# A change to a kernel

A Trainium2 kernel in raw Bass. Each change is traced through the code before it is run; then its result is given, and at the end why.

## The inputs

From the reference program:

~~~python
D_MODEL = 1024
BATCH = 1
SEQ = 256
DEPTH = 2
HEAD_DIM = 64
ROPE_THETA = 10000.0
A_Q_HEADS = 8
A_KV_HEADS = 2
A_WINDOW = 128
A_BLOCK = 128
B_Q_HEADS = 8
B_Q_RANK = 256
B_IDX_HEADS = 8
B_IDX_DIM = HEAD_DIM
B_TOPK_MAX = 256
B_QBLOCK = 128
C_HEADS = 16
C_BLOCK = 256
C_TOPK = 3
C_QCHUNK = 16
D_FF = 4 * D_MODEL
N_EVEN = (DEPTH + 1) // 2
N_ODD = DEPTH // 2
DN_ALPHA = (2 * DEPTH) ** 0.25
DN_BETA = (8 * DEPTH) ** -0.25
LN_EPS = 1e-5
RMS_EPS = 1e-6
AB_WIDTHS = (A_Q_HEADS * HEAD_DIM, A_KV_HEADS * HEAD_DIM, A_KV_HEADS * HEAD_DIM,
             B_Q_RANK, HEAD_DIM, HEAD_DIM, B_IDX_DIM, B_IDX_HEADS)
AB_IN_WIDTH = sum(AB_WIDTHS)
AB_MIX_WIDTH = (A_Q_HEADS + B_Q_HEADS) * HEAD_DIM
C_WIDTH = C_HEADS * HEAD_DIM
GRID_W = 64
NUM_MIXERS = 2
MIX_WIDTH = D_MODEL
A_HEADS = MIX_WIDTH // HEAD_DIM
A_WIN_ROWS = 8
A_WIN_COLS = 16
B_Q_HEADS_2 = MIX_WIDTH // HEAD_DIM
B_KV_HEADS = 4
B_QBLK = 128
ROPE_SECTION = HEAD_DIM // 2
PLE_DIM = 256
NORM_EPS = 1e-6
def setup_inputs(seed=0):
    out = dict(first_inputs(seed))
    for name, value in second_inputs(seed + 1).items():
        if name != "x":
            out[name + "_2"] = value
    return out
def setup_inputs(seed=0):
    import zlib
    import numpy as np
    out = dict(_drawn_inputs(seed))
    spreads = {}
    factors = {'ab_q_norm': 8.0,
     'ab_sinks': 8.0,
     'norm_g_2': 3.835,
     'a_rpb_2': 6.535,
     'b_q_norm_2': 8.0,
     'b_k_norm_2': 8.0,
     'ple_norm_g_2': 4.694}
    for name, (base, spread) in spreads.items():
        noise = np.random.default_rng([zlib.crc32(name.encode()), seed]).standard_normal(out[name].shape)
        drawn = base * np.exp(spread * noise) if base else spread * noise
        out[name] = __import__('jax').numpy.asarray(drawn.astype(out[name].dtype))
    for name, factor in factors.items():
        out[name] = (out[name] * factor).astype(out[name].dtype)
    return out
~~~

## The kernel

This version passes the check below. Parts that the changes do not touch are left out, as marked.

~~~python
from contextlib import ExitStack
import numpy as np
import concourse.bass as bass
from concourse import mybir
F32 = mybir.dt.float32
F32R = mybir.dt.float32r
BF16 = mybir.dt.bfloat16
I32 = mybir.dt.int32
U32 = mybir.dt.uint32
ALU = mybir.AluOpType
ACT = mybir.ActivationFunctionType
AX = mybir.AxisListType.X
P = 128
S = 256
T = S // P
D = 1024
KD = D // P
HD = 64
# ... lines 19 to 23 left out
SCALE = HD ** -0.5
# ... lines 25 to 27 left out
IW_SCALE = 8 ** -0.5 * HD ** -0.5
# ... lines 29 to 43 left out
TURNED_OUT = ("window", "sparse", "causal")
# ... lines 45 to 54 left out
N_VEC_A = 104
VEC_B = {"ln_g": 0, "ln_b": 32, "norm_g": 64, "ple_g": 80, "q_norm": 96}
N_VEC_B = 98
# ... lines 58 to 84 left out
def make_plan(R):
    plan, tiles = [], []
    count = {"split": 0, "ada": 0, "sums": 0, "product": 0, "job": 0, "rows": 0, "cut": 0, "pair": 0, "index": 0, "gated": 0, "ssq": 0, "high": 0, "x": 0, "half": 0}
# ... lines 88 to 94 left out
    def tick(name, n=1):
        count[name] += n
        return count[name]
    def rows():
        return tick("rows")
    def add(kind, **k):
        plan.append({"kind": kind, **k})
        return plan[-1]
    def banks(pairs=None):
        if pairs is None:
            b = 2 * (pair[0] % 2)
            pair[0] += 1
            pairs = (b, b + 1)
# ... lines 108 to 119 left out
    def job(kind, pairs=None, **k):
        return add(kind, banks=banks(pairs), job=tick("job"), **k)
    def linear(w, c0, width, kc, lhs, end, between=None):
        return linears([(w, c0, width, kc, lhs, end)], between)[0]
    def opened(w, c0, width, kc, lhs, end, pairs=None):
        held, own = [], {}
        step = min(4, kc)
        v = w.rearrange("(k p) n -> p k n", p=P)
        def emit(h, ahead=None, ts=(0, 1), cut=None, spare=False, look=2, ends=True):
            if not held:
                held.extend(banks(pairs))
            if h not in own:
                own[h] = tile(v[:, h * step:(h + 1) * step, c0:c0 + width], step, width, "split", spare, look)
            elif ts == (1,):
                again(own[h])
            last = h == kc // step - 1
            it = add("tokens", tile=own[h], kc=step, width=width, lhs=lhs, off=h * step, banks=held, first=h == 0, last=last,
                     cut=cut or cuts[lhs][h], enter=h == 0, ahead_by=ahead, ts=ts)
            if 0 in ts:
                it["half"] = tick("half")
            if last and ends:
                it["end"] = end
                it["ends"] = ts if ends is True else ends
            return it
        return emit
    def evicted(*items):
        return [(b, used + 1) for it in items for b, used in it["banks"]]
    def linears(ofs, between=None):
# ... lines 148 to 151 left out
        for h in range(2 if ofs[0][3] > 4 else 1):
            for bk, (w, c0, width, kc, lhs, end) in zip(own, ofs):
# ... lines 154 to 157 left out
                it = add("tokens", tile=n, kc=step, width=width, lhs=lhs, off=h * step, banks=bk, ts=(0, 1), ends=(0, 1),
                         first=h == 0, last=last, cut=(cuts if len(ofs) > 1 else known)[lhs][h], enter=h == 0, half=tick("half"))
# ... lines 160 to 168 left out
    def split_rows(src, chunks, dst, wait, affine=None, halves=(0, 1), turned=None, after=None, pairs=None):
        for half in halves:
            a = 4 * half
            n = min(4, chunks - a)
            nb = (n + 1) // 2
            if turned:
                it = turned[half]
                plan.append(it)
                it["kind"] = "turn_split"
            else:
                it = job("turn_split", pairs if chunks <= 4 else (4 + 2 * half, 5 + 2 * half), src=src, a=a, n=n, dst=dst,
                         wait=wait, affine=affine)
            if src == "x" and updated:
                it["updated"] = updated[half]
            it["banks"] = it["banks"][:nb]
            if nb == 1:
                uses[it["banks"][0][0] + 1] -= 1
            it["after"] = after or []
            it["high"] = tick("high")
            place = it["banks"][0][0] % 4
            it["emptied"] = cut_of.get(place, 0)
            tick("cut", nb)
            cut_of[place] = cut_of[(place + 1) % 4] = count["cut"]
            cuts[dst] = (count["cut"] if a == 0 else cuts[dst][0], count["cut"])
    def split_out(half, last):
        if half == 0:
            projected[0] = max(i["tile"] for i in plan if i["kind"] == "tokens" and i["lhs"] == "ht")
        add("split_out", a=4 * half, after=evicted(last), projected=projected[0], high=tick("high"))
        tick("cut", 2)
        cuts["ht"] = (count["cut"] if half == 0 else cuts["ht"][0], count["cut"])
    projected = [0]
    def gate_row(s, pairs=None):
        how, value = ada_end[s, 2]
        it = job("gate_row", pairs, s=s, how=how, after=value)
        summed[2] = it["job"]
        return it
    def turn(cols, slots, after, wait=0, shared=0, bank=7, engine="act"):
        return add("turn", cols=cols, slots=slots, after=after, wait=wait, shared=shared, engine=engine, banks=banks((bank,)), job=tick("job"))
    def turn_all(cols, slot, after, wait, places):
        got = []
        for i, b in enumerate(places):
            got.append(turn(cols[2 * i:2 * i + 2], (slot + 2 * i, slot + 2 * i + 1), after, wait, bank=b))
        return got
    def prepare(n):
        add("prepare", until=count["split"] - 1 + n)
    def attention(spec):
        g0 = count["pair"]
        tick("pair", len(spec) // 2)
# ... lines 217 to 223 stand in the diff
                scale(p - 1)
        def scale(p):
            if "scaled" not in held[p]:
                add("scale", mode=held[p]["mode"], g=g0 + p, scores=held[p]["banks"])
                held[p]["scaled"] = True
        def probs(p):
            if held[p]["mode"] in TURNED_OUT:
                scale(p)
            add("probs", mode=held[p]["mode"], g=g0 + p, p=p, scores=held[p]["banks"], banks=banks((4, 5)))
# ... lines 233 to 239 stand in the diff
    def ada_tiles(n, bank=None):
        first = count["ada"]
        tick("ada", n)
        for i in range(first, first + n):
            (s, part), k = ADA_ORDER[i // 4], i % 4
            w = R["ada_w"][s // 2, s % 2].rearrange("(k p) n -> p k n", p=P)
            view = w[:, 2 * k:2 * k + 2, part * D:(part + 1) * D]
            if (s, part) in BY_MATMUL:
                tile(view, 2, D, "product")
                if k == 0:
                    ada_bank[s, part] = banks((bank,))[0]
                it = add("ada_product", n=tiles[-1]["n"], s=s, part=part, k=2 * k, banks=[ada_bank[s, part]])
                if k == 3:
                    end = add("ada_rows", s=s, part=part, banks=[ada_bank[s, part]], products=it["n"] + 1, after=summed.get(part))
                    ada_end[s, part] = ("rows", evicted(end))
            else:
                tile(view, 2, D, "sums")
                it = add("ada_sum", n=tiles[-1]["n"], s=s, part=part, k=2 * k, after=summed.get(part) if k == 0 and (s, part) not in LATE else None)
                if k == 3:
                    ada_end[s, part] = ("sums", 2 * (it["n"] + 1))
    def columns(s, part, pairs=None):
        how, value = ada_end[s, part]
        bk = banks(pairs)
        for b, _ in bk[1:]:
            uses[b] -= 1
        it = add("columns", s=s, part=part, how=how, after=value, banks=bk[:1], job=tick("job"))
# ... lines 266 to 268 left out
    def mlp(layer, end):
# ... lines 270 to 301 left out
        def up(g, ada=(), copied=None):
            for j in range(2):
# ... lines 304 to 306 left out
                for h in range(2):
# ... lines 308 to 316 left out
                    if copied and h == 0:
                        over = add("turn_hidden", after=copied, banks=banks((0, 1)), buf=0, c0=0, job=tick("job"))
                        ended(over, over["banks"])
            hid_cut[g] = count["cut"]
        def down(g, ada=()):
            for n in range(2):
                if g == 0:
                    yb[n] = banks((4 + 2 * n, 5 + 2 * n))
                for h in range(2):
# ... lines 326 to 330 left out
                    it = add("tokens", tile=t, kc=4, width=512, lhs=("hid", g % 2), off=h * 4, banks=yb[n], ts=(0, 1), ahead_by=3 - h if g == 3 else None,
                             first=g == 0 and h == 0, last=g == 3 and h == 1, cut=hid_cut[g], enter=g == 0 and h == 0, half=tick("half"))
# ... lines 333 to 341 left out
            for t in range(T):
                for h in range(2):
                    if t:
                        again(parted[h][0])
                    it = add("tokens", tile=parted[h][0], kc=4, width=512, lhs=("hid", 1), off=h * 4, banks=yb[1], ts=(t,),
                             first=False, last=h == 1, cut=hid_cut[3], enter=False, ahead_by=2 - h)
# ... lines 348 to 370 left out
    def across(s, t, places, engines):
        for half in range(2):
            it = add("turn_rows", s=s, t=t, a=4 * half, banks=banks((places[half],)), job=tick("job"), wait=rows_of[s - 1, t]["rows"],
# ... lines 374 to 390 left out
    def halves(first, s, extra, ends):
# ... lines 392 to 395 left out
        first(0, 1, ts=(0,), cut=cuts["ht", 0][0])
# ... lines 397 to 399 left out
        first(0, 2, ts=(1,))
# ... lines 401 to 403 left out
        late = first(1, 2, ts=(1,), ends=ends)
# ... lines 405 to 410 left out
    tick("ada", 8)
    def early_product(part, half, k, bank):
        w = R["ada_w"][0, 0].rearrange("(k p) n -> p k n", p=P)
# ... lines 414 to 418 left out
    def early_columns(part, half, bank):
        add("early_columns", part=part, half=half, first=half == part == 0, after=evicted(early_rows[part, half]), banks=banks((bank,)),
            job=tick("job"))
# ... lines 422 to 426 left out
    early_product(1, 0, 4, 3)
    early_columns(1, 0, 1)
    early = [job("turn_early", (4 + 2 * half, 5 + 2 * half), src="x", a=4 * half, n=4, dst="ht", wait=0,
                 affine=("early", half + 1)) for half in range(2)]
    early = [{**it, "turned": True} for it in early]
    split_rows("x", KD, "ht", 0, ("early", 1), turned=early, halves=(0,))
# ... lines 433 to 514 stand in the diff
    split_out(0, o_last)
    prepare(1)
    ada_tiles(1)
    probs(4)
    scores(6, [], left)
    ada_tiles(1)
    values(4, (low, keys)), probs(5)
    scores(7, [], right)
    ada_tiles(1)
    values(5), probs(6)
    y[0](0, 1, ts=(0,))
# ... lines 526 to 528 left out
    y[0](0, 1, ts=(1,))
    o_last = values(7)
    y[1](0, 1, ts=(0,), look=4)
    split_out(1, o_last)
    y[1](0, 2, ts=(1,))
    last_tiles(0)
    mlp(0, None)
# ... lines 536 to 542 stand in the diff
        return count["rows"]
    def turn_pair(p, items, wait):
        turned[p] = turn([P * p, D + P * p], (p, 8 + p), evicted(*items), wait)
    pair[0] = 0
    q0 = halves(q[0], 2, True, (0, 1))
    k[0](0, 2)
    ada_tiles(1)
    k0 = k[0](1, 2)
    ada_tiles(1)
# ... lines 552 to 593 left out
    def out_rows(i, steps, col):
        w = R[("a" if i == 0 else "b") + "_w_out_2"][0]
        y = [opened(w, n * 512, 512, KD, "ht", ("y_rms", n), (2 * n, 2 * n + 1)) for n in range(2)]
        def split(half):
            rows_of_half = first_gated if i == 0 and half == 0 else gated(half, col)
            split_rows("o", KD, "ht", 0, halves=(half,), after=("gated", rows_of_half["n"]))
        steps(y, split)
        for n in range(2):
            it = y[n](1, 2)
            updated[n] = ("bank", evicted(it))
            if n == 0:
                if i == 0:
                    add("axial_tables")
                split_rows(("p", i), 2, "plt", 0, halves=(0,))
            tick("ssq", 2)
        x_rows(VEC_B["ple_g"] + KD * i, 0)
        linear(R["ple_w_proj_2"][i], 0, 512, 2, "plt", ("tok", 0, 0.5, 512))["ahead_by"] = 2
        x_rows(VEC_B["ple_g"] + KD * i, 1)
        linear(R["ple_w_proj_2"][i], 512, 512, 2, "plt", ("tok", 512, 0.5, 512))["ahead_by"] = 2
        norm_rms(2 * i + 1)
        for n in range(2):
            between = (lambda: x_rows(VEC_B["norm_g"] + KD, 0)) if n and i == 0 else None
            it = linear(R["ple_w_gate_2"][i], n * 512, 512, KD, "ht", ("ple", n, 2 * i + 1), between=between)
            it["x"] = tick("x", 2)
            updated[n] = ("x", it["x"])
            tick("ssq", 2)
    w = R["a_w_in_2"][0]
# ... lines 621 to 627 stand in the diff
    tick("ssq", 4)
    norm_rms(0)
    q0 = add("evict", banks=q0["banks"], tile=q0["tile"], half=q0["half"], end=("tok", 0, (0, 0), 512), ends=(0, 1))
    k0 = k[0](1, 2)
    add("bias_table", rows=rows(), part=0)
    bias_rows = count["rows"]
    v[0](0)
# ... lines 635 to 662 left out
    def after_near(y, split):
# ... lines 664 to 670 left out
        y[1](0, 1, ts=(0,))
        split(1)
        y[1](0, 2, ts=(1,))
    out_rows(0, after_near, 3 * D)
    w = R["b_w_in_2"][0]
    def second_half():
        x_rows(VEC_B["norm_g"] + KD, 1)
        norm_rms(2)
    pair[0] = 0
    kv, q0 = linears([(w, c0, 512, KD, "ht", ("tok", c0, (2, 0), 512)) for c0 in (1024, 0)], second_half)
    kv["k_squares"] = 256
    q0["squares"] = 0
    add("k_norm")
    q1 = opened(w, 512, 512, KD, "ht", ("tok", 512, (2, 0), 512), (0, 1))
    q1(0, 2)
# ... lines 686 to 692 stand in the diff
    q1["squares"] = 1
    add("q_scale", half=0)
    def turn_two(p):
        first = p < 4
        turned[p] = turned[p + 1] = turn([P * p, P * (p + 1)], (p, p + 1), evicted(q0 if first else q1), q0_rows if first else q1_rows,
                                         shared=1 if first else 2)
    g[0](0)
    key_turned = [turn([2560 + P * (j + i) for i in range(2)], (8 + j, 9 + j), evicted(kv), key_rows, bank=6 + j // 2) for j in (0, 2)]
    turn_two(0)
    add("q_rope", what=[(512, 8, None, HD)], half=1, rows=rows(), after=evicted(q1))
    q1_rows = count["rows"]
    g[0](1)
    scores(0, key_turned + [turned[0]])
# ... lines 706 to 730 left out
    for it, after in zip(ordered, ordered[1:]):
        if "tile" in it and it["kind"] != "evict":
            late = after["kind"] in ("turn_split", "ln", "index", "turn_rows")
# ... lines 734 to 740 left out
    for t in tiles:
# ... lines 742 to 746 left out
        until = min(max(given[1], t["n"] + t["look"] + 1), len(split))
# ... lines 748 to 768 left out
def block_kernel(nc, R, out, toeplitz):
    plan, order, split, sum_tiles, product_tiles = make_plan(R)
    p_after = [2 * (max(i["g"] for i in plan if i["kind"] == "probs" and i["mode"] == mode) + 1) for mode in ("near", "full")]
    with ExitStack() as ctx:
        def sb(name, shape, dt=F32):
            return ctx.enter_context(nc.sbuf_tensor(name, shape, dt))
        def sem(name):
            return ctx.enter_context(nc.semaphore(name))
# ... lines 777 to 780 left out
        plt_hi = sb("plt_hi", [P, 2, S], F32R)
        plt_lo = sb("plt_lo", [P, 2, S], F32R)
        tok = sb("tok", [P, T, 4 * D])
# ... lines 784 to 787 left out
        full = sb("full", [P, 4, 512])
        probs = sb("probs", [P, 2, 2, T, S])
        probs_t = sb("probs_t", [P, 2, 4, P])
        biased = sb("biased", [P, 2, T, S])
# ... lines 792 to 794 left out
        vec = sb("vec", [P, N_VEC_A + N_VEC_B + T])
# ... lines 796 to 800 left out
        sinr = sb("sinr", [P, T, HD])
        gain = sb("gain", [P, 2, HD])
        stats = sb("stats", [P, T, 2, 6])
        meanvar = sb("meanvar", [P, T, 2])
        ssq = sb("ssq", [P, T, 2])
        rms = sb("rms", [P, 4, 2, T])
# ... lines 807 to 812 stand in the diff
        rs = sb("rs", [P, PAIRS_HELD, T, 2])
        sink_exp = sb("sink_exp", [P, PAIRS_HELD, T, 2])
        iw = sb("iw", [P, T, 8])
        top8 = sb("top8", [P, 8])
        maskb = sb("maskb", [P, 3, P], BF16)
        smask = sb("smask", [P, T, S], BF16)
        def over(owner, offset, name, shape, dt=F32):
            return nc.alloc_sbuf_tensor_at(name, shape, dt, offset=nc.lookup_mloc(owner).addr + offset)
        w_spare = over(probs, 0, "w_spare", [P, TILE], F32R)
        w_lo = over(raw, 0, "w_lo", [P, RAW_SLOTS, TILE], F32R)
        hid_hi = over(tok, 0, "hid_hi", [P, 2, KD, S], F32R)
        hid_lo = over(tok, 2 * KD * S * 4, "hid_lo", [P, 2, KD, S], F32R)
        g_row = over(near_bias, 0, "g_row", [P, D])
        b_row = over(near_bias, 4 * D, "b_row", [P, D])
        ada_sum = over(near_bias, 12 * D, "ada_sum", [P, 3, D])
        late_sum = over(qkt, 0, "late_sum", [P, 2, D])
        gate_row = over(near_bias, 8 * D, "gate_row", [P, D])
        score = over(plt_hi, 0, "score", [P, T, S])
        near_rev = over(qkt, 0, "near_rev", [P, 48, GRID])
        rpb_rows = over(qkt, 12 * D, "rpb_rows", [16, 7, 128])
        rpb_in_rows = over(probs_t, 0, "rpb_in_rows", [16, 7, 31])
        early_consts = over(qkt, 8 * D, "early_consts", [P, N_CONST - N_KEPT])
        ax = over(near_bias, 8 * D, "ax", [P, 2, 2, T, HD])
        angle = over(biased, 0, "angle", [P, 3, T, HD])
        junk = over(biased, 0, "junk", [P, 512])
        g_final = over(near_bias, 0, "g_final", [P, D])
        q_square = over(near_bias, 12 * D, "q_square", [P, 2, T, 512])
        k_square = over(near_bias, 20 * D, "k_square", [P, T, 256])
        q_sum = over(smask, 0, "q_sum", [P, T, 8])
        q_norm = over(smask, 2 * T * 8 * 4, "q_norm", [P, T, 16])
        p_rows = over(probs, 0, "p_rows", [P, T, S])
        pool_a = over(biased, 0, "pool_a", [P, 512])
        pool_b = over(biased, 2 * D, "pool_b", [P, 512])
        assert nc.lookup_mloc(near_bias).dims[1] >= 24 * D
        bank = [ctx.enter_context(nc.psum_tensor(f"bank{b}", [P, 512], F32)) for b in range(8)]
# ... lines 848 to 862 left out
        low_done = sem("low_done")
# ... lines 864 to 876 left out
        rows_ready = sem("rows_ready")
        silu_ready = sem("silu_ready")
        early_affine = sem("early_affine")
        affine_ready = sem("affine_ready")
        resid_done = sem("resid_done")
        first_rows = sem("first_rows")
# ... lines 883 to 888 stand in the diff
        scores_ready = sem("scores_ready")
        negmax_ready = sem("negmax_ready")
        band_ready = sem("band_ready")
        probs_ready = sem("probs_ready")
        probs_turned = sem("probs_turned")
        head_out = sem("head_out")
# ... lines 895 to 957 left out
        def _(sp):
            def vectors():
                sp.dma_start(vec[:, :], R["vectors"]).then_inc(vec_in, 16)
                sp.dma_start(consts[:, :], R["consts"][:, 0:N_KEPT]).then_inc(const_in, 16)
            def early():
                sp.dma_start(early_consts[:, :], R["consts"][:, N_KEPT:N_CONST]).then_inc(early_in, 16)
            for r, t in enumerate(order):
# ... lines 965 to 967 left out
                if r == 4:
                    sp.dma_start(x[:, :, :], R["x"][0].rearrange("(t p) d -> p t d", p=P)).then_inc(x_in, 16)
# ... lines 970 to 979 left out
            for t in range(T):
                sp.wait_ge(rows_ready, plan[-1]["rows"] - T + t + 1)
# ... lines 982 to 984 left out
        def _(pool):
            norms = {(i["s"], i["t"]): i for i in plan if i["kind"] == "ln"}
            tables = [i["rows"] for i in plan if i["kind"] == "bias_table"]
            def bias_rows():
                nc.gpsimd.memset(rpb_rows[:, :, :], 0.0).then_inc(pool_step, 1)
                pool.dma_start(rpb_in_rows[:, :, :], R["a_rpb_2"][0, :, 4:11, :]).then_inc(rpb_in, 16)
# ... lines 991 to 998 left out
                for i, part in enumerate((1, 0)):
                    if i:
                        pool.wait_ge(rows_ready, tables[0])
# ... lines 1002 to 1006 left out
            def gate_bias(s):
                pool.dma_start(gate_row[:, :], R["ada_b"][s // 2, s % 2, 2 * D:3 * D].partition_broadcast(P)).then_inc(gate_in, 16)
            pool.wait_ge(product_done, 7)
            pool.dma_start(sinks[:, 0, :], R["ab_sinks"][0].partition_broadcast(P)).then_inc(misc_in, 16)
            pool.dma_start(gain[:, 0, :], R["b_q_norm_2"][0].partition_broadcast(P)).then_inc(misc_in, 16)
            pool.dma_start(gain[:, 1, :], R["b_k_norm_2"][0].partition_broadcast(P)).then_inc(misc_in, 16)
            for s in range(N_SUB):
# ... lines 1014 to 1020 left out
                pool.dma_start(g_row[:, :], R["ln_g"][s // 2, s % 2].partition_broadcast(P)).then_inc(row_in, 16)
                pool.dma_start(b_row[:, :], R["ln_b"][s // 2, s % 2].partition_broadcast(P)).then_inc(row_in, 16)
# ... lines 1023 to 1025 left out
                if s < 3:
                    pool.wait_ge(rows_ready, norms[s, 1]["rows"])
# ... lines 1028 to 1030 left out
                for t in range(T):
                    pool.wait_ge(rows_ready, norms[s, t]["rows"])
# ... lines 1033 to 1037 left out
            for i in range(2):
                pool.wait_ge(probs_turned, p_after[i])
                pool.dma_start(p_rows[:, :, :], R["p_2"][i, 0].rearrange("(t p) d -> p t d", p=P)).then_inc(p_in[i], 16)
                if i == 0:
# ... lines 1042 to 1055 left out
                    pool.dma_start(g_final[:, :], R["final_norm_g_2"].partition_broadcast(P)).then_inc(final_in, 16)
        @block.scalar
        def _(act):
            steps = [0]
            def link(ins):
                steps[0] += 1
                ins.then_inc(act_step, 1)
                act.wait_ge(act_step, steps[0])
# ... lines 1064 to 1068 left out
            def high_part(n):
                t = split[n]
                act.wait_ge(raw_in[t["slot"]], t["full"])
                if t["prior"] is not None:
                    act.wait_ge(tile_done, t["prior"] + 1)
# ... lines 1074 to 1076 left out
            def squares(t, n):
                nc.scalar.activation(junk[:, :], x[:, t, n * 512:(n + 1) * 512], ACT.Square,
                                     accum_out=ssq[:, t, n:n + 1]).then_inc(ssq_ready, 1)
# ... lines 1080 to 1083 left out
            nc.scalar.activation(cs[:, 1, :], vec[:, VEC_A["c"]:VEC_A["c"] + KD], ACT.Tanh, scale=0.5).then_inc(tanh_ready, 1)
# ... lines 1085 to 1087 left out
            for it in plan:
# ... lines 1089 to 1093 left out
                elif kind == "low_rank":
                    for b, used in it["after"]:
                        act.wait_ge(bank_free[b], used)
                    for t in range(T):
                        nc.scalar.activation(junk[:, 0:256], tok[:, t, 768:1024], ACT.Square, accum_out=ssq[:, t, 0:1]).then_inc(ssq_ready, 1)
# ... lines 1099 to 1123 left out
                elif kind == "turn_rows" and it["engine"] == "act":
# ... lines 1125 to 1129 left out
                    for c in range(4):
                        k = it["a"] + c
                        ins = nc.scalar.activation(full[:, b % 4, c * P:(c + 1) * P], bank[b][:, c * P:(c + 1) * P], ACT.Identity,
                                                   scale=aff[:, it["s"], 0, k:k + 1], bias=aff[:, it["s"], 1, k:k + 1])
                    ins.then_inc(bank_free[b], 1)
                    act.wait_ge(bank_free[b], used + 1)
                    nc.scalar.activation(ht_hi[:, it["a"]:it["a"] + 4, it["t"] * P:(it["t"] + 1) * P],
                                         full[:, b % 4, :].rearrange("p (c s) -> p c s", c=4), ACT.Copy).then_inc(high_copied, 1)
# ... lines 1138 to 1156 left out
                elif kind in ("tokens", "hidden", "up_tokens", "turn_hidden", "evict"):
# ... lines 1158 to 1160 left out
                    if end is None:
# ... lines 1162 to 1166 left out
                    elif end == "hidden":
# ... lines 1168 to 1173 left out
                            act.wait_ge(job_done, it["job"])
                        if it["emptied"]:
                            act.wait_ge(split_done, it["emptied"])
                        link(nc.scalar.activation(full[:, b, :], bank[b][:, :], ACT.Relu))
                        nc.scalar.activation(full[:, b, :], full[:, b, :], ACT.Square).then_inc(bank_free[b], 1)
                        act.wait_ge(bank_free[b], used + 1)
                        nc.scalar.activation(hid_hi[:, it["buf"], c0:c0 + 2, :],
# ... lines 1181 to 1192 stand in the diff
                            ins.then_inc(bank_free[b], 1)
                            if "k_squares" in it:
                                act.wait_ge(bank_free[b], used + 1)
                                n = it["k_squares"]
                                nc.scalar.activation(k_square[:, t, :], tok[:, t, c0:c0 + n], ACT.Square).then_inc(key_squares, 1)
                            if "squares" in it:
                                act.wait_ge(bank_free[b], used + 1)
                                nc.scalar.activation(q_square[:, it["squares"], t, :], tok[:, t, c0:c0 + width], ACT.Square).then_inc(squares_ready, 1)
# ... lines 1201 to 1204 left out
                    elif end[0] == "ple":
                        act.wait_ge(rms_ready, end[2] + 1)
                        for t, (b, used) in enumerate(it["banks"]):
                            came(act, it, t)
                            nc.scalar.activation(full[:, 2 * end[1] + t, :], bank[b][:, :], ACT.Tanh, scale=rms[:, end[2], 1, t:t + 1])\
# ... lines 1210 to 1228 left out
                elif kind == "scores":
                    mode, g = it["mode"], it["g"]
                    for j in range(2):
# ... lines 1232 to 1242 left out
                        for t in range(T):
                            m = head_cols(mode, t)
                            src = biased[:, j, t, :] if mode == "near" else bank[b][:, t * S:t * S + m]
# ... lines 1246 to 1248 left out
                        ins.then_inc(probs_ready if mode == "near" else bank_free[b], 1)
# ... lines 1250 to 1255 left out
                elif kind == "values" and it["mode"] in TURNED_OUT:
                    b, _ = it["banks"][0]
                    act.wait_ge(head_out, 2 * it["g"] + 2)
                    nc.scalar.activation(out_turned[:, it["heads"][0][4] // 2, :], bank[b][:, 0:S], ACT.Copy).then_inc(bank_free[b], 1)
# ... lines 1260 to 1277 left out
        def _(pe):
            def enter(banks):
                for b, used in banks:
                    if used:
                        pe.wait_ge(bank_free[b], used)
            for it in plan:
                kind = it["kind"]
                if kind == "early_product":
# ... lines 1286 to 1292 left out
                    pe.wait_ge(raw_in[t["slot"]], t["full"])
# ... lines 1294 to 1308 left out
                elif kind == "ada_product":
# ... lines 1310 to 1314 left out
                    pe.wait_ge(raw_in[t["slot"]], t["full"])
# ... lines 1316 to 1338 left out
                elif kind == "gate_row":
# ... lines 1340 to 1342 left out
                    else:
                        enter(it["after"])
# ... lines 1345 to 1352 left out
                elif kind == "turn_early" or kind == "turn_split" and not it.get("turned"):
                    enter(it["banks"])
                    if it["src"] == "x":
                        pe.wait_ge(const_in, 16)
                        pe.wait_ge(x_in, 16)
                    if it["wait"] and it["src"] != "xhat":
                        pe.wait_ge(rows_ready, it["wait"])
                    if "updated" in it:
                        how, value = it["updated"]
                        if how == "x":
# ... lines 1363 to 1368 stand in the diff
                        enter(it["after"])
                    if it["src"][0] == "p":
                        pe.wait_ge(p_in[it["src"][1]], 16)
                    for t in range(T):
                        if it["src"] == "xhat":
                            pe.wait_ge(rows_ready, it["wait"] - T + t + 1)
                        for c in range(it["n"]):
                            b = it["banks"][c // 2][0]
                            o = (c % 2) * S + t * P
                            mm = nc.tensor.transpose(bank[b][:, o:o + P], source(it, t, it["a"] + c), ident)
                    mm.then_inc(job_done, 1)
                elif kind == "turn":
                    enter(it["banks"])
                    enter(it["after"])
                    if it["shared"]:
                        pe.wait_ge(pool_rows, it["shared"])
                    if it["wait"]:
                        pe.wait_ge(rows_ready, it["wait"])
                    b, _ = it["banks"][0]
                    for c, col in enumerate(it["cols"]):
                        for t in range(T):
                            o = c * S + t * P
# ... lines 1391 to 1411 left out
                            nc.tensor.matmul(dst, a_hi[:, c, rows], lo[:, k, :], start=it["first"] and k == 0, stop=False)
# ... lines 1413 to 1416 left out
                elif kind == "turn_rows":
                    enter(it["banks"])
                    pe.wait_ge(rows_ready, it["wait"])
# ... lines 1420 to 1465 left out
                elif kind in ("scores", "index"):
# ... lines 1467 to 1487 left out
                    for mm in done:
                        mm.then_inc(index_scores if mode == "index" else scores_ready, 1)
# ... lines 1490 to 1537 left out
        def _(dve):
            steps = [0]
            def link(ins):
                steps[0] += 1
                ins.then_inc(dve_step, 1)
                dve.wait_ge(dve_step, steps[0])
            def affine(at):
                shift, scale = mod[:, at, 0:KD], mod[:, at, KD:2 * KD]
# ... lines 1546 to 1580 left out
            def rope(it, cos, sin, groups, half, tiles=range(T)):
                for n, (col, nh, dup, step) in enumerate(it["what"]):
                    for t in tiles:
# ... lines 1584 to 1595 left out
                        if n == len(it["what"]) - 1 and t == tiles[-1]:
                            ins.then_inc(rows_ready, 1)
                            dve.wait_ge(rows_ready, it["rows"])
# ... lines 1599 to 1630 left out
            for it in plan:
                kind = it["kind"]
                if kind == "ada_sum":
# ... lines 1634 to 1637 left out
                    dve.wait_ge(raw_in[ta["slot"]], ta["full"])
# ... lines 1639 to 1650 left out
                elif kind == "early_columns":
# ... lines 1652 to 1655 left out
                    nc.vector.tensor_tensor(mod[:, 0, at:at + 4], bank[b][:, 0:4], vec[:, at:at + 4], ALU.add).then_inc(bank_free[b], 1)
# ... lines 1657 to 1661 left out
                elif kind == "columns":
# ... lines 1663 to 1666 left out
                    dst, src = mod[:, it["s"], at:at + KD], bank[b][:, 0:KD]
                    if it["how"] == "rows":
                        dst, bias = (v.rearrange("p (c i) -> p i c", c=2) for v in (dst, bias))
                        src = src.rearrange("p (i c) -> p i c", c=2)
                    nc.vector.tensor_tensor(dst, src, bias, ALU.add).then_inc(bank_free[b], 1)
# ... lines 1672 to 1749 left out
                elif kind in ("tokens", "hidden", "up_tokens", "turn_hidden"):
# ... lines 1751 to 1761 left out
                    elif end == "hidden":
# ... lines 1763 to 1766 left out
                        nc.vector.tensor_tensor(full[:, b, :], full[:, b, :], full[:, b, :], ALU.mult).then_inc(bank_free[b], 1)
# ... lines 1768 to 1805 left out
                elif kind == "ln":
# ... lines 1807 to 1810 left out
                    nc.vector.tensor_scalar(u[:, t, :], u[:, t, :], meanvar[:, t, 0:1], rstd[:, 0:1], ALU.subtract, ALU.mult).then_inc(rows_ready, 1)
                    dve.wait_ge(rows_ready, it["rows"])
# ... lines 1813 to 1818 left out
                elif kind in ("rms", "final"):
                    dve.wait_ge(ssq_ready, it["ssq"])
                    v = small[:, 0, 0:T]
                    link(nc.vector.tensor_tensor(v, ssq[:, :, 0], ssq[:, :, 1], ALU.add))
                    link(nc.vector.tensor_scalar(v, v, 1.0 / D, RMS_EPS, ALU.mult, ALU.add))
                    rsqrt(v, T)
                    if kind == "rms":
                        link(nc.vector.tensor_copy(rms[:, it["i"], 0, :], rstd[:, 0:T]))
                        nc.vector.tensor_scalar(rms[:, it["i"], 1, :], rstd[:, 0:T], 0.5, None, ALU.mult).then_inc(rms_ready, 1)
# ... lines 1828 to 1830 left out
                    for t in range(T):
                        nc.vector.scalar_tensor_tensor(u[:, t, :], x[:, t, :], rstd[:, t:t + 1], g_final[:, :], ALU.mult, ALU.mult)\
                            .then_inc(rows_ready, 1)
                        dve.wait_ge(rows_ready, it["rows"] - T + t + 1)
                elif kind == "low_rank":
                    dve.wait_ge(ssq_ready, it["ssq"])
# ... lines 1837 to 1847 stand in the diff
                elif kind == "k_norm":
                    for t in range(T):
                        dve.wait_ge(key_squares, t + 1)
                        link(nc.vector.tensor_reduce(small[:, 0, 4 * t:4 * t + 4], k_square[:, t, :].rearrange("p (h d) -> p h d", h=4), AX, ALU.add))
                    v = small[:, 0, 0:4 * T]
                    link(nc.vector.tensor_scalar(v, v, 1.0 / HD, RMS_EPS, ALU.mult, ALU.add))
                    rsqrt(v, 4 * T)
                elif kind == "k_rope":
                    projected(it)
                    col, nh = it["what"][0][0:2]
                    w = nh * HD
                    for t in range(T):
                        q = tok[:, t, col:col + w].rearrange("p (h d) -> p h d", h=nh)
                        link(nc.vector.tensor_tensor(q, q, rstd[:, t * nh:(t + 1) * nh].unsqueeze(2).broadcast_to([P, nh, HD]), ALU.mult))
                    rope(it, lambda t: ax[:, 1, 0, t, :], lambda t: ax[:, 1, 1, t, :], 2, HD // 4)
# ... lines 1863 to 1871 left out
                elif kind == "q_scale":
                    rsqrt(small[:, 0, :], T * 8)
                    dst = q_norm[:, :, 8 * it["half"]:8 * it["half"] + 8]
                    link(nc.vector.tensor_scalar(dst, rstd[:, :].rearrange("p (t h) -> p t h", t=T), -1.0, None, ALU.mult))
                elif kind == "axial_tables":
                    link(nc.vector.tensor_scalar(gain[:, 0, :], gain[:, 0, :], -SCALE, None, ALU.mult))
# ... lines 1878 to 1890 left out
                elif kind == "bias_table":
                    part = it["part"]
                    dve.wait_ge(bias_in[part], 32)
                    dst = near_bias[:, 8 * part:8 * part + 8, :].rearrange("p h (r k) -> p (h r) k", k=GRID)
                    nc.vector.tensor_tensor(dst, const("near").unsqueeze(1).broadcast_to([P, 48, GRID]), near_rev[:, :, ::-1], ALU.subtract)\
                        .then_inc(rows_ready, 1)
# ... lines 1897 to 1903 stand in the diff
                        dve.wait_ge(bank_free[b], used + 1)
                        for t in range(T):
                            m = head_cols("index", t)
                            src, w = biased[:, j, t, 0:m], iw[:, t, i:i + 1]
                            if i == 0:
                                ins = nc.vector.tensor_scalar(score[:, t, 0:m], src, w, None, ALU.mult)
                            else:
                                ins = nc.vector.scalar_tensor_tensor(score[:, t, 0:m], src, w, score[:, t, 0:m], ALU.mult, ALU.add)
                        ins.then_inc(index_used, 1)
                        dve.wait_ge(index_used, i + 1)
                    if it["p"] == 3:
                        for t in range(T):
                            own = score[:, t, t * P:(t + 1) * P]
                            link(nc.vector.tensor_tensor(own, own, maskb[:, 2, :], ALU.subtract))
                elif kind == "topk":
                    for r in range(it["first"], it["first"] + 4):
                        t = r // 8
                        sc = score[:, t, 0:P * (t + 1)]
                        link(nc.vector.max(top8[:, :], sc))
                        link(nc.vector.match_replace(sc, top8[:, :], sc, PICKED))
                    if it["first"] == 12:
# ... lines 1925 to 2000 left out
                elif kind == "gated":
                    for t in range(T):
                        o = u[:, t, it["half"] * 512:(it["half"] + 1) * 512]
                        nc.vector.tensor_tensor(o, o, tok[:, t, it["col"]:it["col"] + 512], ALU.mult).then_inc(gate_done, 1)
# ... lines 2005 to 2007 left out
def kernel(**inputs):
# ... lines 2009 to 2014 left out
    arrays, rows = {}, {}
    for name in _INS:
        a = np.ascontiguousarray(inputs[name])
        arrays[f"in_{name}"] = a
        rows[name] = nc.dram_tensor(f"in_{name}", a.shape, mybir.dt.from_np(a.dtype), kind="ExternalInput").ap()
    arrays["in_vectors"] = np.ascontiguousarray(vectors.T)
    rows["vectors"] = nc.dram_tensor("in_vectors", (P, N_VEC_A + N_VEC_B + T), F32, kind="ExternalInput").ap()
    arrays["in_consts"] = constants()
    rows["consts"] = nc.dram_tensor("in_consts", (P, N_CONST), F32, kind="ExternalInput").ap()
# ... lines 2024 to 2028 left out
~~~

## The check

Each version is built for the chip and then run in the instruction-level simulator with its race detector on. The run must end, and the outputs must be finite and agree with the reference within bounds. A version can fail by a data race, a semaphore race, a deadlock, NaN or inf, wrong values, a read of memory that it has not written, or a refusal by the build. The simulator fills memory that was never written with NaN and refuses most reads of bytes that still belong to an earlier tile.

## Change 1, to the kernel above

~~~diff
--- before.py
+++ after.py
@@ -217,7 +217,7 @@
         held = {}
         def scores(p, turned, pairs=(2, 3), late=False):
             mode, two = spec[2 * p][0], [i[1:] for i in spec[2 * p:2 * p + 2]]
-            if p and mode in TURNED_OUT and not late:
+            if p and mode in TURNED_OUT and late is False:
                 scale(p - 1)
             held[p] = add("scores", mode=mode, heads=two, g=g0 + p, p=p, banks=banks(pairs), after=evicted(*turned))
             if late:
@@ -233,7 +233,7 @@
         def values(p, after=()):
             return add("values", mode=held[p]["mode"], heads=held[p]["heads"], g=g0 + p, p=p, banks=banks((6,)), after=evicted(*after),
                        turned=evicted(next(i for i in plan if i["kind"] == "probs" and i["g"] == g0 + p)))
-        return scores, probs, values
+        return scores, probs, values, scale
     def gated(half, col):
         return add("gated", half=half, col=col + half * 512, n=tick("gated", T))
     ada_end, ada_bank = {}, {}
@@ -433,82 +433,86 @@
     add("first_split")
     w = R["ab_w_in"][0]
     low = opened(w, 512, 512, KD, "ht", ("tok", 512, 1.0, 512), (0, 1))
+    keys = opened(w, 1024, 200, KD, "ht", ("tok", 1024, 1.0, 200), (2, 3))
     aq = opened(w, 0, 512, KD, "ht", ("tok", 0, -SCALE, 512), (2, 3))
-    keys = opened(w, 1024, 200, KD, "ht", ("tok", 1024, 1.0, 200), (0, 1))
     add("next_split", until=1)
     early_product(0, 1, 0, 2)
     low(0, 0, ts=(0,))
     early_product(0, 1, 4, 2)
     early_product(1, 1, 0, 3)
     low(0, 1, ts=(1,))
+    add("next_split", until=2)
     early_product(1, 1, 4, 3)
     early_columns(0, 1, 4)
     early_columns(1, 1, 5)
-    aq(0, 0, ts=(0,))
-    aq(0, 0, ts=(1,))
-    add("next_high", until=2)
+    keys(0, 1)
     split_rows("x", KD, "ht", 0, ("early", 2), turned=early, halves=(1,))
     low = low(1, 2)
     add("rope_tables")
-    tick("ssq", T)
-    add("low_rank", rows=rows(), after=evicted(low), ssq=count["ssq"])
-    cq_rows = count["rows"]
     add("rope", what=[(512, 2, 2304, HD)], rows=rows(), after=evicted(low))
     ak_rows = count["rows"]
-    aq = aq(1, 2)
-    split_rows("cq", 2, "plt", cq_rows, ("vec", VEC_B["q_norm"]), halves=(0,), pairs=(4, 5))
-    add("rope", what=[(0, 8, None, HD)], rows=rows(), after=evicted(aq))
-    aq_rows = count["rows"]
-    keys(0, 2)
+    split_rows("cq", 2, "plt", 0, ("vec", VEC_B["q_norm"]), halves=(0,), after=evicted(low), pairs=(4, 5))
     keys = keys(1, 2)
-    biq = opened(R["ab_w_uiq"][0], 0, 512, 2, "plt", ("tok", 1792, 1.0, 512), (2, 3))(0, 1)
-    aq_turned = turn_all([2304, 2432], 4, evicted(low), ak_rows, (6,)) + turn_all([0, 128, 256, 384], 0, evicted(aq), aq_rows, (4, 5))
+    add("rope", what=[(1024, 2, 2560, P)], rows=rows(), after=evicted(keys))
+    key_rows = count["rows"]
+    biq = opened(R["ab_w_uiq"][0], 0, 512, 2, "plt", ("tok", 1792, 1.0, 512), (0, 1))(0, 1)
     add("rope", what=[(1792, 8, None, HD)], rows=rows(), after=evicted(biq))
     biq_rows = count["rows"]
-    bq = opened(R["ab_w_uq"][0], 0, 512, 2, "plt", ("tok", 1280, -SCALE, 512), (2, 3))(0, 0)
-    add("rope", what=[(1024, 2, 2560, P)], rows=rows(), after=evicted(keys))
-    key_rows = count["rows"]
-    scores, probs, values = attention([("window", h // 2, h % 2, 4 + h // 4, 640 + HD * (h // 4), h) for h in range(8)]
-                                      + [("sparse", 8 + h // 2, h % 2, 6, 1088, 8 + h) for h in range(8)])
+    aq_turned = turn_all([2304, 2432], 4, evicted(low), ak_rows, (6,))
+    aq(0, 0)
+    tick("ssq", T)
+    add("low_rank", after=evicted(low), ssq=count["ssq"])
+    add("prepare", until=6)
+    key_turned = turn_all([2560, 2688], 6, evicted(keys), key_rows, (5,))
+    biq_turned = turn_all([1792, 1920, 2048, 2176], 12, evicted(biq), biq_rows, (7, 4))
+    scores, probs, values, scale = attention([("window", h // 2, h % 2, 4 + h // 4, 640 + HD * (h // 4), h) for h in range(8)]
+                                             + [("sparse", 8 + h // 2, h % 2, 6, 1088, 8 + h) for h in range(8)])
     def index(p, pairs):
         add("index", heads=[(12 + p, half, 7, 2 * p + half) for half in range(2)], p=p, banks=banks(pairs),
             after=evicted(*key_turned, *biq_turned))
     left, right = (0, 1), (2, 3)
-    biq_turned = turn_all([1792, 1920, 2048, 2176], 12, evicted(biq), biq_rows, (7, 4))
-    key_turned = turn_all([2560, 2688], 6, evicted(keys), key_rows, (5,))
+    index(0, left)
+    index(1, (4, 5))
+    index(2, left)
+    aq(1, 1, ts=(0,))
+    index(3, (4, 5))
+    aq = aq(1, 1, ts=(1,))
+    bq = opened(R["ab_w_uq"][0], 0, 512, 2, "plt", ("tok", 1280, ("cq", 0), 512), right)(0, 0)
+    add("rope", what=[(0, 8, None, HD)], rows=rows(), after=evicted(aq))
+    aq_rows = count["rows"]
+    ada_tiles(2, 7)
+    add("topk", first=0)
+    aq_turned += turn_all([0, 128, 256, 384], 0, evicted(aq), aq_rows, (4, 5))
     scores(0, aq_turned, left)
-    index(0, right)
+    ada_tiles(1)
+    scores(1, [], right, late=None)
+    ada_tiles(1)
+    add("topk", first=4)
+    scale(0)
+    scores(2, [], left, late=None)
+    probs(0)
     ada_tiles(1, 7)
-    index(1, (4, 5))
-    ada_tiles(1)
-    index(2, right)
-    index(3, (4, 5))
-    ada_tiles(1)
-    scores(1, [], right)
-    probs(0)
-    add("topk", first=0)
-    ada_tiles(1)
-    scores(2, [], left)
+    scale(1)
+    scores(3, [], right, late=None)
     values(0, (low,))
-    probs(1)
-    ada_tiles(1, 7)
-    add("topk", first=4)
-    scores(3, [], right)
-    values(1)
     add("rope", what=[(1280, 8, None, HD)], rows=rows(), after=evicted(bq))
     bq_rows = count["rows"]
+    probs(1)
     ada_tiles(1)
+    scale(2)
+    values(1)
     probs(2)
+    scale(3)
+    add("topk", first=8)
+    bq_turned = turn_all([1280, 1408, 1536, 1664], 8, evicted(bq), bq_rows, left)
     values(2)
-    add("topk", first=8)
     probs(3)
-    bq_turned = turn_all([1280, 1408, 1536, 1664], 8, evicted(bq), bq_rows, left)
+    add("topk", first=12)
     ada_tiles(1)
     o_last = values(3)
-    add("topk", first=12)
     ada_tiles(1)
     y = [opened(R["ab_w_out"][0], n * 512, 512, KD, "ht", ("y_ln", n, 0), (2 * n, 2 * n + 1)) for n in range(2)]
-    scores(4, key_turned + bq_turned, left)
+    scores(4, key_turned + bq_turned, left, late=None)
     scores(5, [], right, late=True)
     ada_tiles(1, 7)
     columns(1, 0, (6,))
@@ -536,7 +540,7 @@
     w = R["c_w_in"][0]
     q, k, v = ([opened(w, c0 + j * 512, 512, KD, "ht", ("tok", c0 + j * 512, scale, 512), None if j == 0 and c0 < 2 * D else (0, 1))
                 for j in range(2)] for c0, scale in ((0, -SCALE), (D, 1.0), (2 * D, 1.0)))
-    scores, probs, values = attention([("causal", h // 2, h % 2, 8 + h // 2, 2048 + HD * h, h) for h in range(16)])
+    scores, probs, values, scale = attention([("causal", h // 2, h % 2, 8 + h // 2, 2048 + HD * h, h) for h in range(16)])
     turned = {}
     def roped(it, c0):
         add("rope", what=[(c0, 8, None, HD)], rows=rows(), after=evicted(it))
@@ -621,7 +625,7 @@
     q, k, v = ([opened(w, c0 + j * 512, 512, KD, "ht", ("tok", c0 + j * 512, (0, 0), 512), None if j == 0 and c0 < 2 * D else (0, 1))
                 for j in range(2)] for c0 in (0, D, 2 * D))
     g = [opened(w, 3 * D + j * 512, 512, KD, "ht", ("silu", 3 * D + j * 512, (0, 1), 512, j), (0, 1)) for j in range(2)]
-    scores, probs, values = attention([("near", h // 2, h % 2, 8 + h // 2, 2048 + HD * h, h) for h in range(16)])
+    scores, probs, values, scale = attention([("near", h // 2, h % 2, 8 + h // 2, 2048 + HD * h, h) for h in range(16)])
     pair[0] = 0
     q0 = halves(q[0], 4, False, False)
     k[0](0, 2)
@@ -686,7 +690,7 @@
     add("k_rope", what=[(1024, 4, 2560, HD)], rows=rows(), after=evicted(kv))
     key_rows = count["rows"]
     g = [opened(w, (3 + j) * 512, 512, KD, "ht", ("silu", (3 + j) * 512, (2, 1), 512, j), (0, 1)) for j in range(2)]
-    scores, probs, values = attention([("full", h // 2, h % 2, 8 + h // 4, 1280 + HD * (h // 4), h) for h in range(16)])
+    scores, probs, values, scale = attention([("full", h // 2, h % 2, 8 + h // 4, 1280 + HD * (h // 4), h) for h in range(16)])
     q1 = q1(1, 2)
     add("q_rope", what=[(0, 8, None, HD)], half=0, rows=rows(), after=evicted(q0))
     q0_rows = count["rows"]
@@ -807,6 +811,7 @@
         small = sb("small", [P, 3, 16])
         bits = sb("bits", [P, 16], U32)
         rstd = sb("rstd", [P, 16])
+        cq_norm = sb("cq_norm", [P, 2, T])
         sinks = sb("sinks", [P, 2, 8])
         nmx = sb("nmx", [P, PAIRS_HELD, T, 2])
         sums = sb("sums", [P, PAIRS_HELD, T, 2])
@@ -883,6 +888,7 @@
         x_ready = sem("x_ready")
         rms_ready = sem("rms_ready")
         ssq_ready = sem("ssq_ready")
+        cq_normed = sem("cq_normed")
         tanh_ready = sem("tanh_ready")
         angle_ready = sem("angle_ready")
         sin_ready = sem("sin_ready")
@@ -1181,12 +1187,18 @@
                                              full[:, b, :].rearrange("p (c s) -> p c s", c=2), ACT.Copy).then_inc(high_copied, 1)
                     elif end[0] in ("tok", "silu"):
                         c0, scale, width = end[1:4]
-                        if isinstance(scale, tuple):
+                        by_cq = isinstance(scale, tuple) and scale[0] == "cq"
+                        if by_cq:
+                            act.wait_ge(cq_normed, 1)
+                        elif isinstance(scale, tuple):
                             act.wait_ge(rms_ready, scale[0] + 1)
                         for t in it["ends"]:
                             b, used = it["banks"][t]
                             came(act, it, t)
-                            value = rms[:, scale[0], scale[1], t:t + 1] if isinstance(scale, tuple) else scale
+                            if by_cq:
+                                value = cq_norm[:, scale[1], t:t + 1]
+                            else:
+                                value = rms[:, scale[0], scale[1], t:t + 1] if isinstance(scale, tuple) else scale
                             ins = nc.scalar.activation(tok[:, t, c0:c0 + width], bank[b][:, 0:width], ACT.Copy, scale=value)
                             if end[0] == "silu":
                                 ins = nc.scalar.activation(full[:, 2 * end[4] + t, :], bank[b][:, :], ACT.Tanh, scale=value)
@@ -1363,6 +1375,8 @@
                             pe.wait_ge(x_ready, value)
                         else:
                             enter(value)
+                    if it["src"] == "cq":
+                        enter(it["after"])
                     if it["src"] == "o" and it["after"][0] == "gated":
                         pe.wait_ge(gate_done, it["after"][1])
                     elif it["src"] == "o":
@@ -1837,11 +1851,9 @@
                     v = small[:, 0, 0:T]
                     link(nc.vector.tensor_scalar(v, ssq[:, :, 0], 1.0 / 256, RMS_EPS, ALU.mult, ALU.add))
                     rsqrt(v, T)
-                    for t in range(T):
-                        ins = nc.vector.tensor_scalar(tok[:, t, 768:1024], tok[:, t, 768:1024], rstd[:, t:t + 1], None, ALU.mult)
-                        if t == T - 1:
-                            ins.then_inc(rows_ready, 1)
-                            dve.wait_ge(rows_ready, it["rows"])
+                    link(nc.vector.tensor_scalar(cq_norm[:, 0, :], rstd[:, 0:T], -SCALE, None, ALU.mult))
+                    nc.vector.tensor_scalar(cq_norm[:, 1, :], rstd[:, 0:T], IW_SCALE, None, ALU.mult).then_inc(cq_normed, 1)
+                    dve.wait_ge(cq_normed, 1)
                 elif kind == "rope":
                     projected(it)
                     rope(it, lambda t: cosr[:, t, :], lambda t: sinr[:, t, :], 1, HD // 2)
@@ -1897,7 +1909,8 @@
                     dve.wait_ge(rows_ready, it["rows"])
                 elif kind == "index":
                     if it["p"] == 0:
-                        link(nc.vector.tensor_scalar(iw[:, :, :], tok[:, :, 1216:1224], IW_SCALE, None, ALU.mult))
+                        for t in range(T):
+                            link(nc.vector.tensor_scalar(iw[:, t, :], tok[:, t, 1216:1224], cq_norm[:, 1, t:t + 1], None, ALU.mult))
                     for j in range(2):
                         b, used = it["banks"][j]
                         i = it["heads"][j][3]
~~~

### Trace

1. Hunks in order.
- `scores`: the guard becomes `late is False`, so `late=None` skips the automatic `scale(p - 1)`.
- `attention` also returns `scale`; the three later callers unpack four names.
- Main plan: `keys` moves to banks (2, 3) ahead of `aq`, and `biq` to (0, 1). `low_rank` loses `rows`. The cq split gets `after=evicted(low)` and wait 0. The four `index` items move ahead of `bq`, whose end scale becomes `("cq", 0)`. Topk, scale, scores, probs and values items are reordered.
- Allocation: `cq_norm` [128, 2, 2] and semaphore `cq_normed`.
- ACT eviction: `by_cq` path reads `cq_norm`.
- PE `turn_split`: `enter(it["after"])` for src "cq".
- DVE `low_rank`: writes `cq_norm` instead of scaling `tok[:, t, 768:1024]`.
- DVE `index`: `iw` is scaled per t by `cq_norm[:, 1, t:t + 1]`.

2. Guard hunk. `scores(1, [], right, late=None)`: `None is False` is false, so there is no scale, and `if late:` is not taken either. The plan then calls `scale(0)`, `scale(1)`, `scale(2)`, `scale(3)` by hand. `probs(p)` calls `scale(p)` again, but `if "scaled" not in held[p]` suppresses the second. `scores(4, ..., late=None)` comes after `scale(3)`. Each window pair is scaled once. The later `attention` callers simply bind one more name.

3. Algebra of the normalisation. The old code multiplied cq by rstd before the turn; the new code turns raw cq with the per-feature `q_norm`. Each projected row then lacks the factor rstd[t]. For `bq`, `value = cq_norm[:, scale[1], t:t + 1]` with `scale[1]` = 0 is -SCALE * rstd, which restores it. For `biq` the factor goes into `iw` through row 1, IW_SCALE * rstd. That factor is positive, so it passes through a rectified index score. Rope is linear per row, so it commutes. The values are right by design.

4. Does anything read `cq_norm` before it is written? Row 0 is written under `link(...)`, which waits for its completion. Row 1 increments `cq_normed`, and DVE waits for 1. DVE `index` is later in the plan than `low_rank`, so its read is covered. ACT waits `cq_normed` >= 1 before evicting `bq`. The semaphore has a single increment. The scale is a [P, 1] fp32 operand in SBUF, the same form as `rms[:, ..., t:t + 1]`. Two [128, 2, 2] fp32 rows cost 16 bytes. Closed.

5. Does the cq turn read `tok[:, t, 768:1024]` too early? The old wait was `rows_ready` at `cq_rows`; now `it["wait"]` is 0. The new `enter(it["after"])` waits `bank_free` of both `low` banks, and those increments sit on the ACT copies into `tok`. Nothing writes those columns in `low_rank` any more, and the ACT squares only read them. Closed. Removing `rows` from `low_rank` removes both its increment and its own wait, and `rows()` is not called for it, so the counts stay aligned.

6. Banks at the front. `low` holds (0, 1), `keys` holds (2, 3) after the early products there, `biq` takes (0, 1) after `low`, and `aq` takes (2, 3) after `keys`. `index` uses (0, 1), (4, 5), (0, 1), (4, 5). `bq` takes (2, 3) after `aq`. Each use passes through `enter(banks)`, keyed to `bank_free`. Whether each left-out handler frees its bank is not visible, but no printed line disagrees.

7. Moved reads: `bq` is now after `index`. Its operand is "plt", that is `plt_hi` and `plt_lo`. Question: does anything in `index` touch those bytes? The allocation says `score = over(plt_hi, 0, "score", [P, T, S])`. `plt_hi` is [P, 2, S] F32R: 2 * 256 * 4 = 2048 bytes per partition. `score` is [P, 2, 256] fp32: 2048 bytes. They cover each other exactly.

8. Old order on PE: `biq`, `bq`, then `index(0)`. DVE wrote `score` only after `dve.wait_ge(bank_free[b], used + 1)`, which follows the index matmuls through ACT. The Trainium skill says matmuls start and complete in program order, so both projections had finished with `plt_hi` by then. That ordering came entirely from `bq` preceding `index`.

9. New order on PE: `biq`, turns, `aq(0, 0)`, index 0, 1, 2, `aq` t=0, index 3, `aq` t=1, then `bq`. `biq` is still before `index`, so it is safe. `bq` is not.
- First trip, `index(0)`, j = 0, i = 0: DVE runs `tensor_scalar(score[:, t, 0:m], src, w, ...)` for t = 0 and 1. These overwrite `plt_hi`, which still holds the cq high part that `bq` needs.
- Middle trip, `index(1)`, i = 2: `scalar_tensor_tensor` reads and rewrites `score`.
- Last trip, `index(3)`, i = 7: again writes `score`, then `own` is reduced by `maskb`. `topk` first=0 then runs `match_replace(sc, ...)` in place on t = 0.

10. Is there an order between those DVE writes and the `bq` read? `bq` passes `enter` on banks 2 and 3, freed by ACT evicting `aq`, and the split wait for plt, satisfied long before. None of the printed waits names `index_used` or `dve_step`. In the other direction, DVE `index` waits only for `bank_free` of its own score banks and its own `index_used` and `dve_step`. So the last `index` writes, the mask subtraction and the first `topk` are unordered against the PE read of `plt_hi`. The left-out PE lines 1391 to 1411 could hold another wait, but the diff adds none there, and in the old order no such wait was needed.

11. Could the overwrite be ordered yet still harmful? `bq` must enter banks 2 and 3 after the `aq` eviction, whose t=1 part ACT reaches after its index items. `biased` has only two j slots, so the early `score` writes very likely precede `bq`. Then, on a chip, `bq` multiplies index scores as if they were cq. There the result is finite but wrong. The unordered pair in step 10 is met during that same stretch, before any output is compared.

12. Remaining places. PE order is now `scores(2)`, `probs(0)`, then `scores(3)`, `values(0)`, `probs(1)`. The printed ACT text places the exponent and its `bank_free` increment under the `scores` branch, as far as the left-out lines allow, so a reused bank need not wait for a later `probs`. The rest of the probs-slot handling is left out. `junk` shares `biased` with the index scores; both are written by ACT. `iw` for t = 0 and 1 is linked each time.

13. Weighing. The new scale path and its semaphore hold. The reorder breaks the lifetime of `plt_hi`: `score` is written over it while `bq` has still to read it, with no wait between DVE and PE. The race detector should report that pair first. On a chip the sparse queries would come out wrong. Forecast: a data race between the DVE writes of `score` and the `bq` matmul's read of `plt_hi`.

Verdict before the run: it fails with a data race (chance of passing: 5 in 100).

### Result

The version failed with a data race.

~~~text
RaceCondition: Single-core race (core 0)
READ(plt_hi) without proper synchronization with prior op WRITE(score_58) which is DVE instruction #109, but this READ is only synchronized with DVE instructions through #108.
Prior Instruction I-8744 : DVE TensorScalarPtr wait:S[bank_free4]>=6 out=[dt.float32@score_58_set:[[512, 128], [1, 128]]] in=[dt.float32@biased_set:[[1024, 128], [1, 128]], dt.float32@iw_set+6:[[16, 128], [1, 1]], dt.float32@score_58_set:[[512, 128], [1, 128]]] op0=AluOpType.mult reverse0=False op1=AluOpType.add reverse1=False apply_transpose=False is_tensor_scalar_addr=False is_scalar_tensor_tensor=True is_tensor_tensor_scan=False negate_second_output=False 
Current Instruction I-2579 :  PE Matmult wait:S[low_done]>=8 out=[dt.float32@bank2_set:[[512, 128], [1, 512]]] in=[dt.float32r@w_lo_50_set+2048:[[10240, 128], [1, 512]], dt.float32r@plt_hi_set:[[512, 128], [1, 128]]] start_tensor_calc=True stop_tensor_calc=False tile_size=(128, 128) tile_position=(0, 0) 
~~~

## Trying a fix

Steps 9 and 10 found this. The DVE write is `index(3)`, `j` = 0, `t` = 0: `bank_free4` and `iw_set+6` give `i` = 6. The PE read, into `bank2`, is `bq`. `score` needs bytes outside `plt_hi`; `tok[:, 0, 3584:4096]` has no printed use before `mlp(0, None)`.

~~~diff
--- before.py
+++ after.py
@@ -833,5 +833,5 @@
         late_sum = over(qkt, 0, "late_sum", [P, 2, D])
         gate_row = over(near_bias, 8 * D, "gate_row", [P, D])
-        score = over(plt_hi, 0, "score", [P, T, S])
+        score = over(tok, 14 * D, "score", [P, T, S])
         near_rev = over(qkt, 0, "near_rev", [P, 48, GRID])
         rpb_rows = over(qkt, 12 * D, "rpb_rows", [16, 7, 128])
~~~

`score` takes 2048 bytes at 14336, ending at 16384, exactly the end of row 0 of `tok`, so it leaves both cq operands intact and adds no space. `hid_hi` reuses those bytes only in the mlp, behind the layer norm on DVE. The left-out rope lines could use the same columns as scratch, which seems unlikely. The larger risk is a second fault hidden behind this one in the reordered banks, probs slots or topk. Chance of passing: 74 in 100.

The patched version passed the check.

The pass confirms that `score` in row 0 of `tok` clears the race and leaves the values within bounds under the simulator; the patched version was not run on a chip. The patch cures the fault: it keeps the new order and adds no wait. It gives up 2048 bytes of `tok` that no printed line used before `mlp(0, None)`. That the rope lines use no scratch there was a guess at left-out lines.

## Why change 1 failed

The deciding rule is in the code: `score` covers `plt_hi`, so both projections of cq, `biq` and `bq`, must finish their reads of `plt_hi` before DVE first writes `score`. Before the change, `bq` stood ahead of all four `index` items, and TensorE completes matmuls in program order (the Trainium skill's TensorE page).

A chip would be harmed too: scores written earlier replace cq, so making `bq` wait for the `score` writes would leave wrong queries (not run).

The trace in hindsight. Steps 7 to 10 decided it. The message places the write in `index(3)`, as step 10's "the last `index` writes" said. Its synchronization through #108 also supports step 11's guess that "the early `score` writes very likely precede `bq`".

Two slips, neither bearing on the cause. Step 4's "Two [128, 2, 2] fp32 rows cost 16 bytes" is one such tensor, 2 * 2 * 4 = 16 bytes. Step 9's "`biq`, turns, `aq(0, 0)`" puts all turns first: the key and `biq` turns come after `aq(0, 0)`.

Steps 6, 8 and 12 lean on left-out handlers for bank release, the ACT copy of index scores and the probs slots. The patched version's pass shows no fault there in the simulator; it does not show how those handlers are written.

To carry over. When a change moves an operation later in a plan, look up every `over(...)` alias of its operands and check that no operation it now follows writes those bytes after its operands were filled. If one does, making the read wait for that write does not save the value: the write must wait for the read, where the order of the engines allows it, or one of the two tensors must move.
